# A change to a kernel

A Trainium2 kernel in raw Bass. Each change is traced through the code before it is run; then its result is given, and at the end why.

## The inputs

From the reference program:

~~~python
D_MODEL = 1024
BATCH = 1
SEQ = 256
DEPTH = 1
D_MIX = D_MODEL
SC_WIDTH = D_MIX // 4
SC_GROUPS = 4
SC_KERNEL = 3
GDN_WIDTH = D_MIX // 2
GDN_HEADS = 4
GDN_HEAD_DIM = GDN_WIDTH // GDN_HEADS
GDN_CONV = 4
GDN_CHUNK = 64
SB_WIDTH = D_MIX - SC_WIDTH - GDN_WIDTH
SB_HEADS = 4
SB_HEAD_DIM = SB_WIDTH // SB_HEADS
SB_BLOCK = 128
D_FF = 256 * ((8 * D_MODEL // 3 + 255) // 256)
FFN_CONV = 3
NORM_EPS = 1e-6
SPLIT_SIZES = (SC_WIDTH, SC_WIDTH, SC_WIDTH,
               GDN_WIDTH, GDN_WIDTH, GDN_WIDTH, GDN_WIDTH, GDN_HEADS, GDN_HEADS,
               SB_WIDTH, SB_WIDTH, SB_WIDTH)
D_IN_PROJ = 3 * SC_WIDTH + 4 * GDN_WIDTH + 2 * GDN_HEADS + 3 * SB_WIDTH
HEAD_DIM = 64
N_DIFF_HEADS = D_MODEL // 256
DIFF_WIDTH = N_DIFF_HEADS * 2 * HEAD_DIM
N_NAT_HEADS = D_MODEL // 128
NAT_WIDTH = N_NAT_HEADS * HEAD_DIM
MIX_WIDTH = DIFF_WIDTH + NAT_WIDTH
GRID_W = 64
NAT_KH_MAX = 8
NAT_KW = 16
Q_BLOCK = 128
N_EXPERTS = 32
TOP_K = 4
D_FF_EXPERT = D_MODEL
MOE_BLOCK = 128
def setup_inputs(seed=0):
    out = dict(first_inputs(seed))
    for name, value in second_inputs(seed + 1).items():
        if name != "x":
            out[name + "_2"] = value
    return out
def setup_inputs(seed=0):
    import zlib
    import numpy as np
    out = dict(_drawn_inputs(seed))
    spreads = {}
    factors = {'g_post_mix_2': 2.681,
     'lam_k2_2': 8.0,
     'g_subln_2': 2.942,
     'nat_rpb_2': 5.052,
     'g_post_ffn_2': 8.0,
     'b1_2': 8.0,
     'b2_2': 8.0}
    for name, (base, spread) in spreads.items():
        noise = np.random.default_rng([zlib.crc32(name.encode()), seed]).standard_normal(out[name].shape)
        drawn = base * np.exp(spread * noise) if base else spread * noise
        out[name] = __import__('jax').numpy.asarray(drawn.astype(out[name].dtype))
    for name, factor in factors.items():
        out[name] = (out[name] * factor).astype(out[name].dtype)
    return out
~~~

## The kernel

This version passes the check below. Parts that the changes do not touch are left out, as marked.

~~~python
from contextlib import ExitStack
import numpy as np
import concourse.bass as bass
from concourse import mybir
F32 = mybir.dt.float32
I32 = mybir.dt.int32
BF16 = mybir.dt.bfloat16
F32R = mybir.dt.float32r
ALU = mybir.AluOpType
ACT = mybir.ActivationFunctionType
AX_X = mybir.AxisListType.X
P = 128
D = 1024
# ... lines 14 to 16 left out
DFF = 2816
# ... lines 18 to 22 left out
CAP = 32
EPS = 1e-6
# ... lines 25 to 40 stand in the diff
for _j in range(2, NE):
    EXPERT_PIECES += [(_j, r) for r in range(4)] + [(_j - 1, r) for r in ((5,) if _j == 2 else (4, 5))]
EXPERT_PIECES += [(NE - 1, 4), (NE - 1, 5)]
PLACE = {_piece: _n for _n, _piece in enumerate(EXPERT_PIECES)}
assert len(PLACE) == 6 * NE
CO, _at = {}, 0
for _n, _w in (("ident", P), ("ones", P), ("slot", P), ("before", P), ("count", NPMAX),
               ("rank", 2 * NE + 8), ("upto", P), ("same", P), ("after", P), ("level", 6 * GCH), ("eye", GCH), ("later", GCH),
               ("dist", 2 * L), ("window", 64)):
# ... lines 50 to 52 left out
NLASTING = 3 * P
NROUTING = CO["upto"][0]
VO, _at = {}, 0
for _n, _w in (("norm_mix", 8), ("norm_ffn", 8), ("pre_mix", 8), ("pre_ffn", 8), ("sconv", 6),
               ("gconv", 48), ("gnorm", 1), ("subln", 1), ("lam", 4), ("c", 8), ("ab", 64),
               ("alog", 4), ("dtb", 4), ("brt", NE), ("fconv", PUP * 12), ("router", KC * NE)):
    VO[_n] = (_at, _w)
    _at += _w
NVEC = _at
def first_block_and_moe(nc, consts, vecs, stream, bada, rows, natb, w1, w2, b1, b2, x, out):
    ctx = ExitStack()
    with ctx:
# ... lines 65 to 71 left out
        def S(name):
            if name not in sems:
                sems[name] = ctx.enter_context(nc.semaphore(name))
            return sems[name]
        NORMS = [1, 2, 3, "m", 4, "e"]
# ... lines 77 to 83 stand in the diff
                      "lamp nlam d_var d_scaled yd_lo stack mask lgs cnr perm cum_in"))
        STEPS = {engine: names.split() for engine, names in STEPS.items()}
# ... lines 86 to 88 left out
        def step(name):
            engine = engine_of(name)
            return S(engine), STEPS[engine].index(name) + 1
        def signal(name):
            engine = engine_of(name)
            signalled[engine].append(name)
            assert signalled[engine] == STEPS[engine][:len(signalled[engine])], name
            return S(engine), 1
# ... lines 97 to 99 left out
        def bank(b, n=1):
            return flat[:, 512 * b:512 * (b + n)]
        def three(ap, a):
            return ap.rearrange("p (a b) -> p a b", a=a)
        ring = three(at(0, NLOW * NPIECE), NLOW)
# ... lines 105 to 111 left out
        BC = VEC + NVEC
        EX = BC + 3072
        assert TOTAL - EX >= 5888 + 150
        WFIN, G1B, G2B = (at(BC + 1024 * i, 1024) for i in range(3))
# ... lines 116 to 118 left out
        def vec(name):
            o, w = VO[name]
            return at(VEC + o, w)
        ident, ones, before, after = const("ident"), const("ones"), const("before"), const("after")
# ... lines 123 to 144 left out
        MODC = small(32)
        GW1, GW2 = small(8), small(8)
# ... lines 147 to 172 left out
        SC = [W(6, 512), at(WORK + 6 * 1024 + 512, 512)]
# ... lines 174 to 190 left out
        def slot_of(n):
            s = n % NSLOT
            return ring[:, s, :] if s < NLOW else at((base + 4096, CST + NROUTING, SM + 248)[s - NLOW], NPIECE)
# ... lines 194 to 209 left out
        MAXPASS = L // CAP
# ... lines 211 to 218 left out
        PP, GP = (three(at(CST + CO[name][0], T * NPMAX), T) for name in ("before", "count"))
        assert CO["count"][0] + T * NPMAX <= NROUTING and CST + NROUTING + NPIECE <= BC + 2048
        OH, OHB = at(A8_AT, NPMAX), at(A8_AT + NPMAX, CAP // 2).bitcast(BF16)
        SEL = three(at(A8_AT + NPMAX + CAP // 2, T * CAP), T)
# ... lines 223 to 230 stand in the diff
        def wait_hi(eng, i, past_up=None):
            past_up = i > I_UP if past_up is None else past_up
            if not past_up and i in (0, I_UP):
                eng.wait_ge(S("hi_dve"), (0, I_UP).index(i) + 1)
# ... lines 235 to 240 left out
        def piece(eng, n):
            eng.wait_ge(S(f"slot{n % NSLOT1}_loaded"), 16 * taken(n))
            return ring[:, n % NSLOT1, :]
        def width_of(n):
            return 1024 * (2 * PUP - 4 * (PDN - 1)) if PIECE_OF[n] == ("dn", PDN - 1) else NPIECE
        def used(n):
            part, j = PIECE_OF[n]
# ... lines 248 to 255 left out
        def _(sp):
            sp.dma_start(X[:, 0, :], x[:, 0:D]).then_inc(S("x0_in"), 16)
            sp.dma_start(X[:, 1, :], x[:, D:2 * D]).then_inc(S("x1_in"), 16)
            sp.dma_start(at(CST, NLASTING), consts[:, 0:NLASTING]).then_inc(S("ident_in"), 16)
            sp.dma_start(at(VEC, NVEC), vecs).then_inc(S("vec_in"), 16)
            def load(n):
# ... lines 262 to 300 stand in the diff
            sp.wait_ge(*used(N_OF["in2", 5]))
            expert_piece(0, 2)
            expert_piece(1, 7)
            sp.wait_ge(S("sc_in"), 16)
            expert_piece(0, 4)
            sp.dma_start(B2, b2).then_inc(S("b_in"), 16)
            sp.wait_ge(*used(N_OF["out", 0]))
            expert_piece(0, 1)
            expert_piece(1, 6)
            sp.wait_ge(S("nat_ov"), 4)
            expert_piece(0, 5)
            sp.wait_ge(*used(N_OF["out", 1]))
            expert_piece(0, 0)
            expert_piece(0, 3)
            sp.wait_ge(S("logits"), 1)
            expert_piece(1, NLOW + 1)
            sp.wait_ge(S("h2r"), T)
            expert_piece(1, NLOW)
            sp.wait_ge(*step("cum_in"))
# ... lines 320 to 323 left out
            def released(last, r):
                if r < 3:
                    sp.wait_ge(S("wused"), 3 * last + r + 1)
                else:
                    sp.wait_ge(S(("w1", "w2_half", "w2")[r - 3]), last + 1)
            of_last, of_expert = None, None
            for n in range(NSLOT, 6 * NE):
# ... lines 331 to 333 left out
                turn = EXPERT_PIECES[n][0]
# ... lines 335 to 338 left out
            for t in range(T):
                sp.wait_ge(S("x5"), t + 1)
                sp.dma_start(out[:, 1024 * t:1024 * t + 1024], X[:, t, :]).then_inc(S("stored"), 16)
            sp.wait_ge(S("stored"), 32)
# ... lines 343 to 385 left out
        def split_columns(i, slot, hi, regions, norm=None, past_up=None, between=None):
            first = [len(regions) == 2 or j % 2 == 0 for j in range(len(regions))]
# ... lines 388 to 410 left out
        def in_regions(j):
            made = []
# ... lines 413 to 458 left out
        def _(pe):
            mm = nc.tensor.matmul
            def keep_busy(b, n, width):
                for _ in range(n):
                    mm(flat[:, 512 * b:512 * b + width], ident, at(CST, width), start=True, stop=True)
# ... lines 464 to 475 left out
            last.then_inc(*signal("ab"))
# ... lines 477 to 481 left out
            last.then_inc(*signal("ab_sum"))
# ... lines 483 to 488 left out
            mm(flat[:, 2056:2064], same, A8, start=True, stop=True).then_inc(*signal("gcol"))
# ... lines 490 to 493 left out
            last.then_inc(*signal("gb"))
# ... lines 495 to 500 left out
            last.then_inc(*signal("kk"))
# ... lines 502 to 507 left out
            last.then_inc(*signal("krow"))
# ... lines 509 to 514 left out
            last.then_inc(*signal("xi_t"))
# ... lines 516 to 562 left out
            last.then_inc(*signal("vrow"))
# ... lines 564 to 567 left out
            last.then_inc(*signal("qsum"))
# ... lines 569 to 594 left out
            last.then_inc(*signal("uw"))
# ... lines 596 to 602 left out
            last.then_inc(*signal("b0"))
# ... lines 604 to 606 left out
            last.then_inc(*signal("a12"))
# ... lines 608 to 610 left out
            last.then_inc(*signal("qq13"))
# ... lines 612 to 640 left out
            last.then_inc(*signal("qq2"))
            in_hi(6, 1, 2)
            pe.wait_ge(*step("a1"))
            states(1, S1, A1T).then_inc(*signal("s2"))
            pe.wait_ge(*step("qq13_in"))
            through(1, S1).then_inc(*signal("o0"))
# ... lines 647 to 649 left out
            states(2, S2, A2T).then_inc(*signal("s3"))
# ... lines 651 to 681 left out
            def turn_gated(t):
                pe.wait_ge(S("og"), t + 1)
                for h in range(NH):
                    last = nc.tensor.transpose(flat[:, 1024 + 512 * t + 128 * h:1024 + 512 * t + 128 * h + 128],
                                               OG[:, 512 * t + 128 * h:512 * t + 128 * h + 128], ident)
# ... lines 687 to 693 stand in the diff
                        last = mm(bank(ADA_BANK[g])[32 * q:32 * q + 32], silc[:, k:k + 1].broadcast_to([P, 32]),
                                  wp[:, i, 512 * q:512 * q + 512], start=(k == 0), stop=(k == KC - 1))
                last.then_inc(S("ada"), 1)
            def picks(g, b):
                for k in range(4):
                    last = mm(flat[:, 512 * b + 4 * k:512 * b + 4 * k + 4], MODR[g][:, 128 * k:128 * k + 128], ident[:, 0:128:32],
                              start=True, stop=True)
                return last
            def gate_rows(i, b):
                for h in range(2):
                    q = 2 * i + h
                    last = mm(bank(b + h), ident[:, 32 * q:32 * q + 1].broadcast_to([P, P]), MODR[1 + i], start=True, stop=True)
                last.then_inc(S("gtb"), 1)
            def mo_rows(turn, t):
                j, wh = ((0, HI[1]), (1, HI[0]))[turn]
                wl = LO[N_OF["mo", j] % NSLOT1]
                pe.wait_ge(S("mo_w_hi"), turn + 1)
# ... lines 711 to 716 left out
                pe.wait_ge(S("mo_w_lo"), turn + 1)
# ... lines 718 to 745 left out
            pe.wait_ge(S("modr"), 1)
            picks(0, 6).then_inc(*signal("modc0"))
# ... lines 748 to 753 left out
            def up(j, i, slot, hi, norm=None, past_up=None, between=None):
                o = 512 * (4 + 2 * (j % 2))
                regions = [(flat[:, o + 256 * c:o + 256 * c + 256], slice(128 * c, 128 * c + 128), None) for c in range(4)]
                split_columns(i, slot, hi, regions, norm, past_up, between)[-1].then_inc(S("up"), 1)
# ... lines 758 to 761 left out
            for j in range(UPEEL):
                if j == 1:
                    pe.wait_ge(S("modr"), 2)
# ... lines 765 to 773 left out
            for j in range(PDN):
# ... lines 775 to 778 left out
                pe.wait_ge(S("gt"), min(2 * j + 2, PUP))
# ... lines 780 to 799 left out
            picks(1, 6).then_inc(*signal("modc1"))
            gate_rows(0, 4)
            ada(8)
            ada(9)
            pe.wait_ge(S("xw"), T)
# ... lines 805 to 810 stand in the diff
                    b, a0 = 4 + g % 3, 256 * (g % 2)
                    if j in (2, 5):
                        made.append((g, bank(b), slice(0, 512), g % 2, True, True))
                    else:
                        made += [(g, flat[:, 512 * b + 256 * c:512 * b + 256 * c + 256], slice(a0 + 128 * c, a0 + 128 * c + 128),
# ... lines 816 to 821 left out
            def in2_hi(j, r0, r1):
# ... lines 823 to 826 left out
                for g, o, cols, t, opens, closes in regions[r0:r1]:
                    if opens and g == 0:
                        pe.wait_ge(S("gtb_in"), 1)
# ... lines 830 to 838 left out
            def in2_lo(j, r0, r1):
                n = N_OF["in2", j]
                wl = three(LO[n % NSLOT1], KC)
                if r0 == 0:
                    pe.wait_ge(S("lo_ready"), SPLIT.index(n) + 1)
# ... lines 844 to 860 left out
            def turn(v):
# ... lines 862 to 880 left out
            def diff_turned():
# ... lines 882 to 886 left out
                last.then_inc(*signal("yd_turned"))
            def nat_apply(p):
# ... lines 889 to 891 left out
                for kt in range(T):
                    for i in range(2):
                        n = 2 * p + i
                        o = 3584 + 256 * (p % 2)
                        last = mm(flat[64 * i:64 * i + 64, o:o + 256], NV[:, 512 * kt + 64 * n:512 * kt + 64 * n + 64],
# ... lines 897 to 915 stand in the diff
            score_pair(2)
# ... lines 917 to 919 left out
            turn(0)
# ... lines 921 to 970 left out
            out_hi(1, 0, 3, 4)
# ... lines 972 to 978 stand in the diff
                pe.wait_ge(S(evacuated), 2 * 1 + T)
# ... lines 980 to 982 left out
            last.then_inc(*signal("lgp"))
# ... lines 984 to 986 left out
            pe.wait_ge(*step("stack"))
            for t in range(T):
                last = mm(flat[:, 2560 + 32 * t:2560 + 32 * t + 32], LP[:, 128 * t:128 * t + 128], STACK, start=True, stop=True)
            last.then_inc(*signal("lg"))
            for k in range(4, KC):
                last = nc.tensor.transpose(flat[:, 128 * k:128 * k + 128], HT[:, k, 0:128], ident)
            last.then_inc(S("h2r"), 1)
# ... lines 994 to 999 stand in the diff
            mm(flat[:, 3104:3136], ones, MASK[:, 0, :], start=False, stop=True)
            for t in range(T):
                mm(flat[0:32, 3136:3137], MASK[:, t, :], ones[:, 0:1], start=(t == 0), stop=(t == T - 1))
# ... lines 1003 to 1012 stand in the diff
              .then_inc(*signal("posrow"))
# ... lines 1014 to 1024 left out
            pe.wait_ge(S("h2r_in"), 2)
# ... lines 1026 to 1030 left out
            mm(flat[0:1, 2720:2721], CNR[0:32], ones[0:32, 0:1], start=True, stop=True).then_inc(*signal("cum"))
# ... lines 1032 to 1034 left out
            pe.wait_ge(S("oh"), 1)
            for t in range(T):
# ... lines 1037 to 1042 stand in the diff
                    o = 1024 * t + 256 * q
                    last = mm(flat[:, o:o + 256], SGT[r, 128 * t:128 * t + 128], YS[r, :], start=False, stop=False,
                              skip_group_check=True)
                last.then_inc(S(signal), 1)
            def up1(loaded):
                for kk in range(4):
                    wp = loaded(kk)
                    for b in range(2):
                        for q in range(4):
                            last = mm(flat[32 * q:32 * q + 32, 2048:2560], XG[:, b, 32 * kk:32 * kk + 32],
                                      wp[:, 2048 * b + 512 * q:2048 * b + 512 * q + 512],
                                      start=(kk == 0 and b == 0), stop=(kk == 3 and b == 1))
                        if kk == 0 and b == 0:
                            for q in range(4):
                                mm(flat[32 * q:32 * q + 32, 2048:2560], OHB[0:3 * NE, :], B1P[0:3 * NE, 512 * q:512 * q + 512],
                                   start=False, stop=False)
# ... lines 1059 to 1068 stand in the diff
                                  wp[:, 1024 * (c % 4) + 256 * q:1024 * (c % 4) + 256 * q + 256],
                                  start=(c == 0), stop=(c == KC - 1))
                    if c == 3:
                        last.then_inc(S("w2_half"), 1)
                last.then_inc(S("w2"), 1)
            def up_pass(p, loaded):
# ... lines 1075 to 1081 left out
                gather_transpose()
                pe.wait_ge(S("act"), p + 1)
# ... lines 1084 to 1090 stand in the diff
                scatter(0, "scat_a")
                pe.wait_ge(S("sg"), p + 1)
                pe.wait_ge(S("xg"), made + 1)
                for t in range(T):
                    last = nc.tensor.transpose(flat[:, 3840 + 128 * t:3840 + 128 * t + 128], SG[:, t, :], ident)
                last.then_inc(S("sgtp"), 1)
# ... lines 1097 to 1103 stand in the diff
                    last = mm(flat[:, 512 + 128 * t:512 + 128 * t + 128], GATE4[:, t, :], ident, start=True, stop=True)
                last.then_inc(*signal("gtp"))
                pe.wait_ge(*step("gtt_in"))
                for t in range(T):
                    o = 2560 + NPMAX * t
                    last = mm(flat[:, o:o + NPMAX], GTT[0:32, 128 * t:128 * t + 128], OH[0:32], start=True, stop=True)
                last.then_inc(*signal("gp"))
# ... lines 1111 to 1117 left out
            def loader(j):
                def loaded(r):
                    n = PLACE[j, r]
                    s = n % NSLOT
                    pe.wait_ge(S(f"slot{s}_loaded"), 16 * (slot_base[s] + n // NSLOT + 1))
                    return slot_of(n)
                return loaded
            def passes_of(j):
                return (pe.value_load(passes[0:1, j:j + 1], min_val=0, max_val=NPMAX - 1),
                        pe.value_load(passes[0:1, j + NE:j + NE + 1], min_val=1, max_val=MAXPASS))
# ... lines 1128 to 1136 stand in the diff
            downs(0, first, turns, first + turns)
            first, turns = passes_of(1)
            ups(1, first, turns)
            for j in range(2, NE):
# ... lines 1141 to 1143 left out
                first, turns = next_first, next_turns
# ... lines 1145 to 1153 left out
            def link(ins):
                n[0] += 1
                ins.then_inc(S(name), 1)
                eng.wait_ge(S(name), n[0])
            return link
        def table_of(func, to=1):
# ... lines 1160 to 1168 left out
        def act_rstd(i):
            a = nc.scalar
            act_square(i)
            a.wait_ge(S("rinv"), ROOTS.index(i) + 1)
# ... lines 1173 to 1193 left out
        def w_hi(eng, i):
            n = SPLIT[i]
            slot = piece(eng, n)
# ... lines 1197 to 1199 left out
            if eng is nc.vector:
                eng.tensor_copy(HI[i % 2], slot).then_inc(S("hi_dve"), 1)
            else:
                w = width_of(n)
                eng.activation(HI[i % 2][:, 0:w], slot[:, 0:w], ACT.Copy).then_inc(S("hi_act"), 1)
        def w_lo(i):
            v, s, w = nc.vector, SPLIT[i] % NSLOT1, width_of(SPLIT[i])
            wait_hi(v, i)
            v.tensor_tensor(LO[s][:, 0:w], ring[:, s, 0:w], HI[i % 2][:, 0:w].bitcast(F32), ALU.subtract).then_inc(S("lo_ready"), 1)
        def rows_hi(n, dst, signal):
            a = nc.scalar
            a.activation(dst, piece(a, n), ACT.Copy).then_inc(S(signal), 1)
        def rows_lo(n, hi, ready, turn, signal):
            v, s = nc.vector, n % NSLOT1
            v.wait_ge(S(ready), turn)
            v.tensor_tensor(LO[s], ring[:, s, :], hi.bitcast(F32), ALU.subtract).then_inc(S(signal), 1)
        def dve_rstd(link, i):
# ... lines 1217 to 1220 left out
            v.wait_ge(S("rstd"), ROOTS.index(i) + 1)
# ... lines 1222 to 1250 left out
        def _(a):
# ... lines 1252 to 1256 left out
            f(three(HI[0], KC)[:, :, 256:512], three(piece(a, SPLIT[0]), KC)[:, :, 256:512], ACT.Copy).then_inc(S("hi0_act"), 1)
            a.wait_ge(*step("ab"))
# ... lines 1259 to 1286 left out
            a.wait_ge(*step("gb"))
# ... lines 1288 to 1290 left out
            f(silc, vec("c"), ACT.Silu).then_inc(*signal("silc"))
# ... lines 1292 to 1295 left out
            a.wait_ge(*step("krow"))
# ... lines 1297 to 1304 left out
            a.wait_ge(*step("xi_t"))
# ... lines 1306 to 1319 left out
            a.wait_ge(*step("vrow"))
# ... lines 1321 to 1335 left out
            a.wait_ge(*step("uw"))
# ... lines 1337 to 1390 left out
            for j in range(PUP):
                a.wait_ge(S("up"), j + 1)
# ... lines 1393 to 1411 left out
            a.wait_ge(S("rinv"), ROOTS.index(3) + 1)
# ... lines 1413 to 1453 left out
            a.wait_ge(*step("lams"))
# ... lines 1455 to 1493 left out
            a.wait_ge(*step("yd_turned"))
# ... lines 1495 to 1518 left out
            def root(norm, t):
                a.wait_ge(S("rinv"), ROOTS.index((norm, t)) + 1)
# ... lines 1521 to 1545 left out
            a.wait_ge(*step("lgp"))
            f(LP, flat[:, 2048:2304], ACT.Copy).then_inc(*signal("lgp_in"))
            table_of(ACT.Exp)
            for t in range(T):
                a.wait_ge(S("h2r"), t + 1)
                f(H2R[:, t, :], bank(2 * t, 2), ACT.Copy).then_inc(S("h2r_in"), 1)
            a.wait_ge(*step("lgs"))
            f(EE, EE, ACT.Exp).then_inc(*signal("ee"))
            a.wait_ge(*step("pmt"))
# ... lines 1555 to 1565 left out
            def ups(j, kept, limit=MAXPASS):
                first, turns = passes_of(j, limit)
                with a.Fori(0, turns) as r:
# ... lines 1569 to 1576 left out
                    f(kept[:, bass.ds(256 * r, 256)], flat[:, 3328:3584], ACT.Copy).then_inc(S("at_kept"), 1)
            def downs(j):
                first, turns = passes_of(j, MAXPASS)
                with a.Fori(0, turns) as r:
                    p = first + r
                    a.wait_ge(S("sgtp"), p + 1)
                    a.wait_ge(S("scat"), p + 1)
                    f(SGT, flat[:, 3840:4096], ACT.Copy).then_inc(S("sgt_in"), 1)
                    a.wait_ge(S("w2"), p + 1)
                    f(YS, flat[:, 2816:3072], ACT.Copy).then_inc(S("y_in"), 1)
            ups(0, ATALL)
            a.wait_ge(*step("gtp"))
# ... lines 1589 to 1595 left out
                downs(2 * i + 2)
            downs(NE - 1)
# ... lines 1598 to 1603 stand in the diff
        @block.vector
        def _(v):
            link = linked(v, "dve_chain")
            tt, ts, stt = v.tensor_tensor, v.tensor_scalar, v.scalar_tensor_tensor
# ... lines 1608 to 1610 left out
            stt(XN[:, 1, :], X[:, 1, :], 1.0, X[:, 1, :], ALU.mult, ALU.mult, accum_out=ssq[:, 1:2]).then_inc(S("ssq"), 1)
            dve_rstd(link, 1)
            v.wait_ge(S("vec_in"), 16)
            link(v.tensor_copy(WAB[:, :, 0:8], three(vec("ab"), KC)))
# ... lines 1615 to 1618 left out
            v.tensor_copy(three(HI[0], KC)[:, :, 0:256], three(piece(v, SPLIT[0]), KC)[:, :, 0:256]).then_inc(S("hi_dve"), 1)
# ... lines 1620 to 1622 left out
            ab = flat[:, 2560:2576].rearrange("p (t c) -> p t c", t=T)
            v.wait_ge(*step("ab_sum"))
# ... lines 1625 to 1634 left out
            stt(three(A8, T), three(u8, T), -1.0, ea4.unsqueeze(1).broadcast_to([P, T, 4]), ALU.mult, ALU.mult).then_inc(*signal("a8"))
            v.wait_ge(*step("gcol"))
# ... lines 1637 to 1659 left out
            gb = flat[:, 3072:4096].rearrange("p (m c) -> p m c", m=M8)
# ... lines 1661 to 1665 left out
            v.wait_ge(*step("kk"))
# ... lines 1667 to 1698 left out
            v.wait_ge(*step("qsum"))
# ... lines 1700 to 1712 left out
            v.wait_ge(*step("a12"))
# ... lines 1714 to 1716 left out
            v.wait_ge(*step("qq13"))
# ... lines 1718 to 1723 left out
            v.wait_ge(*step("qq2"))
# ... lines 1725 to 1759 left out
            def modulation(g):
                v.wait_ge(S("bada_in"), 16 * (g + 1))
                v.wait_ge(S("ada"), 4 * g + 4)
                tt(MODR[g], MODR[g], bank(ADA_BANK[g]), ALU.add).then_inc(S("modr"), 1)
            def moved(b, j0, n, to):
                picked = flat[:, 512 * b:512 * b + 16].rearrange("p (k j) -> p j k", j=4)[:, j0:j0 + n]
                link(v.tensor_copy(MODC[:, to:to + 4 * n].rearrange("p (j k) -> p j k", j=n), picked))
# ... lines 1767 to 1769 left out
            for hp in range(2):
                s1, s2 = three(SB1[hp], 2), three(SB2[hp], 2)
# ... lines 1772 to 1776 left out
            for hp in range(2):
                s2 = three(SB2[hp], 2)
                v.wait_ge(S("sb_tail"), hp + 1)
                tt(s2, s2, banks_of(hp), ALU.add).then_inc(S("sb_lb"), 1)
            for hp in range(2):
                s2 = three(SB2[hp], 2)
                v.wait_ge(S("sb_exped"), hp + 1)
                tt(s2[:, :, 0:128], s2[:, :, 0:128], mask, ALU.mult)
                tt(s2[:, :, 256:384], s2[:, :, 256:384], mask, ALU.mult).then_inc(S("sb_a"), 1)
# ... lines 1786 to 1791 left out
            v.wait_ge(*step("modc0"))
# ... lines 1793 to 1836 left out
            v.wait_ge(*step("modc1"))
            moved(6, 2, 2, 16)
            v.wait_ge(S("rows_in"), 16)
            v.wait_ge(S("gtb"), 1)
            tt(G1B, G1B, bank(4, 2), ALU.mult).then_inc(S("gtb_in"), 1)
# ... lines 1842 to 1846 left out
            v.wait_ge(S("rstd"), ROOTS.index(3) + 1)
# ... lines 1848 to 1853 left out
            for t in range(T):
                stt(X[:, t, :], X[:, t, :], ROOT4[:, t:t + 1], WFIN, ALU.mult, ALU.mult).then_inc(S("x3"), 1)
# ... lines 1856 to 1867 left out
            modulation(2)
            b1_rest(1, 2 * NE)
# ... lines 1870 to 1880 stand in the diff
            v.wait_ge(*step("nlam"))
            nb = NB.rearrange("p (r w) -> p r w", w=64)
# ... lines 1883 to 1886 left out
            def softmax(u):
                s = SC[u % 2]
                s3 = three(s, T)
# ... lines 1890 to 1895 left out
                if u < 8:
                    slope = 2.0 ** (-8.0 * (u // 2 + 1) / NH)
                    stt(s, const("dist"), -slope, z, ALU.mult, ALU.add).then_inc(S("sc_in"), 1)
# ... lines 1899 to 1902 left out
                v.tensor_reduce(nmx[:, 2 * (u % 2):2 * (u % 2) + 2], s3, AX_X, ALU.max, negate=True).then_inc(S("nmax"), 1)
            def weigh(u):
# ... lines 1905 to 1907 left out
                s3 = three(SC[u % 2], T)
# ... lines 1909 to 1981 left out
            def by_gate(i, banks, gate):
                hs = slice(512 * (i % 2), 512 * (i % 2) + 512)
                tt(XN[:, i // 2, hs], bank(banks[i]), gate[:, hs], ALU.mult).then_inc(S("by_gate"), 1)
# ... lines 1985 to 1987 left out
            def residual_half(i):
                t, hs = i // 2, slice(512 * (i % 2), 512 * (i % 2) + 512)
                stt(X[:, t, hs], XN[:, t, hs], rstd[:, t:t + 1], X[:, t, hs], ALU.mult, ALU.add).then_inc(S("x4"), 1)
# ... lines 1991 to 1996 left out
            v.wait_ge(S("rstd"), ROOTS.index(("m", 0)) + 1)
            v.wait_ge(S("by_gate"), 2)
# ... lines 1999 to 2001 left out
            by_gate(2, OUT_BANKS, G1B)
            v.wait_ge(S("ssq"), squares_m + 4)
            inverse(1)
            by_gate(3, OUT_BANKS, G1B)
            v.wait_ge(S("rstd"), ROOTS.index(("m", 1)) + 1)
# ... lines 2007 to 2012 stand in the diff
            for t in range(T):
                v.wait_ge(S("rstd"), ROOTS.index((4, t)) + 1)
                v.wait_ge(S("x4"), 2 * t + 2)
                ts(XN[:, t, :], X[:, t, :], rstd[:, t:t + 1], None, ALU.mult).then_inc(S("xn"), 1)
            for t in range(T):
                v.wait_ge(S("xT"), 4 * 3 + 2 * t + 1)
                for k in range(4):
                    last = ts(HT[:, k, 128 * t:128 * t + 128], flat[:, 1024 * t + 128 * k:1024 * t + 128 * k + 128],
                              GW2[:, k:k + 1], MODC[:, 16 + k:17 + k], ALU.mult, ALU.add)
                last.then_inc(S("hT_dve"), 1)
            v.tensor_reduce(STACK, ident.rearrange("p (q e) -> p e q", q=4), AX_X, ALU.add).then_inc(*signal("stack"))
            v.wait_ge(*step("stack"))
# ... lines 2025 to 2030 stand in the diff
            link(v.tensor_copy(LX[:, :, 0:32], LG))
# ... lines 2032 to 2039 left out
            v.wait_ge(*step("pos"))
# ... lines 2041 to 2052 left out
            slot = const("slot")
# ... lines 2054 to 2059 left out
            v.wait_ge(*step("posrow"))
# ... lines 2061 to 2066 left out
            stt(OH[0:32], count, CCE[0:32], OH[0:32], ALU.is_ge, ALU.mult).then_inc(S("oh"), 1)
# ... lines 2068 to 2071 left out
            v.wait_ge(*step("cum"))
# ... lines 2073 to 2077 left out
            v.tensor_copy(passes[0:1, 64:65], flat[0:1, 2720:2721]).then_inc(*signal("cum_in"))
            v.wait_ge(*step("pp"))
# ... lines 2080 to 2092 left out
            def bias_row(p):
                v.tensor_copy(OHB[0:3 * NE, :], OH[0:3 * NE, bass.ds(p, 1)].broadcast_to([3 * NE, CAP])).then_inc(S("ohb"), 1)
# ... lines 2095 to 2098 left out
            def swiglu(p):
# ... lines 2100 to 2104 left out
                stt(LIN, LIN, 1.0, GLU, ALU.add, ALU.mult).then_inc(S("hid"), 1)
# ... lines 2106 to 2114 left out
            def ups(j):
                first, turns = passes_of(j, MAXPASS)
# ... lines 2117 to 2122 left out
            def downs(j, kept, limit=MAXPASS):
                first, turns = passes_of(j, limit)
                with v.Fori(0, turns) as r:
# ... lines 2126 to 2128 left out
                    v.tensor_copy(AT, kept[:, bass.ds(256 * r, 256)]).then_inc(S("at_in"), 1)
# ... lines 2130 to 2132 left out
            v.wait_ge(*step("gp"))
# ... lines 2134 to 2137 left out
            with v.Fori(0, NE // 2 - 1) as i:
                ups(2 * i + 2)
                downs(2 * i + 1, ATALL)
# ... lines 2141 to 2146 stand in the diff
            v.wait_ge(S("ssq"), SQUARES["e"])
            s4 = ssq.rearrange("p (t h) -> p t h", t=T)
# ... lines 2149 to 2155 stand in the diff
                stt(X[:, t, :], XN[:, t, :], rstd[:, t:t + 1], X[:, t, :], ALU.mult, ALU.add).then_inc(S("x5"), 1)
def _constants():
    c = np.zeros((P, NCONST), np.float32)
    i, j = np.arange(P)[:, None], np.arange(P)[None, :]
# ... lines 2160 to 2190 left out
def _layout(inputs):
# ... lines 2192 to 2194 left out
    vec = np.zeros((P, NVEC), np.float32)
# ... lines 2196 to 2223 left out
    order = np.concatenate([sl(768 + 512, 512), sl(768 + 1024, 512), sl(768, 512), sl(2824, 512), sl(2824 + 512, 256),
                            sl(768 + 1536, 512), sl(0, 768)], 1)
    ada = g["w_ada_2"][0].reshape(4, 2, P, 3, 2048).transpose(3, 0, 2, 1, 4).reshape(-1, P, NPIECE)
    mo = np.concatenate([g["w_mix_out"][0][256:768], g["w_mix_out"][0][0:256], g["w_mix_out"][0][768:1024]])
    up = g["w_ffn_up"][0].reshape(D, 2, PUP, 256).transpose(0, 2, 1, 3).reshape(D, 2 * DFF)
# ... lines 2229 to 2236 stand in the diff
    dr = (r[None, :] - r[:, None]) + 7
    dc = np.clip(c[None, :] - c[:, None], -15, 15) + 15
    nb = g["nat_rpb_2"][0][:, dr[:, None, :, None], dc[None, :, None, :]].reshape(8, T, P, L)
    w1 = g["w1_2"][0].reshape(NE, 4, 2, P, 4, 256, 2).transpose(0, 1, 3, 2, 4, 6, 5).reshape(NE * 4, P, NPIECE)
    w2 = g["w2_2"][0].reshape(NE, 2, 4, P, 1024).transpose(0, 1, 3, 2, 4).reshape(NE * 2, P, NPIECE)
# ... lines 2242 to 2260 left out
~~~

## The check

Each version is built for the chip and then run in the instruction-level simulator with its race detector on. The run must end, and the outputs must be finite and agree with the reference within bounds. A version can fail by a data race, a semaphore race, a deadlock, NaN or inf, wrong values, a read of memory that it has not written, or a refusal by the build. The simulator fills memory that was never written with NaN and refuses most reads of bytes that still belong to an earlier tile.

## Change 1, to the kernel above

~~~diff
--- before.py
+++ after.py
@@ -25,16 +25,23 @@
 BIG = 1.0e30
 NPIECE = 4096
 PIN, PADA, PMO, PUP, PDN, PIN2, POUT = 7, 12, 2, 11, 6, 6, 2
+NSLOT1, NLOW, NSLOT = 4, 8, 11
+IN_SLOT = (
+    "inp0 inp4 mo0 up0 up4 up8 dn1 dn3 dn5 ada11 in24",
+    "inp1 inp5 ada2 ada5 up1 up5 up9 dn2 ada9 in21 out0",
+    "inp2 inp6 mo1 ada7 up3 up7 dn0 dn4 ada10 in22 in25",
+    "inp3 ada1 ada4 up2 up6 up10 in20 in23 out1")
+SIDE = (0, 3, 6, 8)
+PIECES = [(_part, _j) for _part, _count in (("inp", PIN), ("ada", PADA), ("mo", PMO), ("up", PUP), ("dn", PDN), ("in2", PIN2), ("out", POUT))
+          for _j in range(_count)]
 N_OF = {}
-for _part, _ns in (("inp", range(PIN)), ("ada", (7, 9, 11, 13, 15, 17, 19, 14, 37, 34, 36, 41)), ("mo", (8, 10)),
-                   ("up", (12, 21, 23, 18, 16, 25, 27, 22, 20, 29, 31)), ("dn", (26, 24, 33, 28, 30, 32)),
-                   ("in2", (35, 40, 38, 39, 44, 42)), ("out", (45, 43))):
-    for _j, _n in enumerate(_ns):
-        N_OF[_part, _j] = _n
+for _s, _names in enumerate(IN_SLOT):
+    for _i, _name in enumerate(_names.split()):
+        _piece, = [(_part, _j) for _part, _j in PIECES if f"{_part}{_j}" == _name]
+        N_OF[_piece] = NSLOT1 * _i + _s
 PIECE_OF = {_n: _piece for _piece, _n in N_OF.items()}
-NSTREAM = len(N_OF)
-assert sorted(PIECE_OF) == list(range(NSTREAM))
-NSLOT1, NLOW, NSLOT = 4, 8, 11
+ROW_OF = {_piece: _i for _i, _piece in enumerate(PIECES)}
+assert len(PIECE_OF) + len(SIDE) == len(PIECES)
 NPMAX = 64
 NE = 32
 EXPERT_PIECES = [(0, r) for r in range(6)] + [(1, r) for r in range(5)]
@@ -77,7 +84,7 @@
         SQUARES = dict(zip(NORMS, np.cumsum([T, T, 2 * T, 4, 4, 4]).tolist()))
         ROOTS = [1, 2, 3, ("m", 0), ("m", 1), (4, 0), (4, 1), "e"]
         STEPS = dict(
-            pe_step=("ab ab_sum gcol gb kk krow xi_t vrow qsum at uw b0 a12 qq13 qq2 s2 o0 s3 o modc0 modc1 modc2 lams yd_turned lgp lg pos pmt posrow cum pp gtp gp"),
+            pe_step=("ab ab_sum gcol gb kk krow xi_t vrow qsum at uw b0 a12 qq13 qq2 s2 o0 s3 o modc0 modc1 lams yd_turned modc2 lgp lg pos pmt posrow cum pp gtp gp"),
             act_step=("ab_in e_gates gl decays ksilu silc dt krow_in vsilu xi_in sk_root qsilu q_squares vrow_in "
                       "uw_in s1 s2_in s3_in o_squares o_root elam d_root yd_hi lgp_in ee gtt_in"),
             dve_step=("wab gu a8 egl dt_arg scales xit qs atm qe a1 qq13_in a2 qq2_in o_var sc_prod "
@@ -223,8 +230,9 @@
         passes = ctx.enter_context(nc.sbuf_tensor("passes", [1, 72 + 2 * NE], I32))
         H2R = XN
         LP, STACK, GATE4 = XN[:, 0, 0:256], AT[:, 0:NE], three(AT, T)
-        slot_base = [len([n for n in range(NSTREAM) if n % NSLOT1 == s]) if s < NSLOT1 else 0 for s in range(NSLOT)]
+        slot_base = [len(names.split()) for names in IN_SLOT] + [0] * (NSLOT - NSLOT1 - 1) + [len(SIDE)]
         block = ctx.enter_context(nc.Block())
+        LAST_SLOT = (6 * NE - 1) % NSLOT
         def taken(n, slots=NSLOT1):
             return n // slots + 1
         I_UP = SPLIT.index(N_OF["up", 0])
@@ -262,39 +270,60 @@
                 if n >= NSLOT1:
                     sp.wait_ge(*used(n - NSLOT1))
                 w = width_of(n)
-                sp.dma_start(ring[:, n % NSLOT1, 0:w], stream[n][:, 0:w]).then_inc(S(f"slot{n % NSLOT1}_loaded"), 16)
+                sp.dma_start(ring[:, n % NSLOT1, 0:w], stream[ROW_OF[PIECE_OF[n]]][:, 0:w]).then_inc(S(f"slot{n % NSLOT1}_loaded"), 16)
+            def load_aside(j):
+                turn = SIDE.index(j)
+                if turn:
+                    sp.wait_ge(S("ada"), SIDE[turn - 1] + 1)
+                sp.dma_start(slot_of(NSLOT - 1), stream[ROW_OF["ada", j]]).then_inc(S(f"slot{NSLOT - 1}_loaded"), 16)
             load(N_OF["inp", 0])
             sp.dma_start(at(CST + NLASTING, NCONST - NLASTING), consts[:, NLASTING:]).then_inc(S("const_in"), 16)
             for j in range(1, 5):
                 load(N_OF["inp", j])
             sp.wait_ge(S("xT"), 4)
             sp.dma_start(MODR[0], bada[:, 0:512]).then_inc(S("bada_in"), 16)
-            for piece_ in (("inp", 5), ("inp", 6), ("ada", 0), ("mo", 0), ("ada", 1), ("ada", 2), ("mo", 1), ("ada", 3), ("ada", 4),
-                           ("up", 0), ("ada", 5), ("ada", 6), ("ada", 7)):
+            load(N_OF["inp", 5])
+            load_aside(0)
+            for piece_ in (("inp", 6), ("ada", 1), ("mo", 0), ("ada", 2)):
                 load(N_OF[piece_])
-            load(N_OF["up", 1])
+            load_aside(3)
+            for piece_ in (("mo", 1), ("ada", 4), ("ada", 5)):
+                load(N_OF[piece_])
+            load_aside(6)
+            for piece_ in (("up", 0), ("up", 2), ("ada", 7), ("up", 1)):
+                load(N_OF[piece_])
             sp.dma_start(MODR[1], bada[:, 512:1024]).then_inc(S("bada_in"), 16)
             sp.dma_start(at(BC, 3072), rows).then_inc(S("rows_in"), 16)
-            for j in range(2, PUP):
+            for j in (3, 4):
                 load(N_OF["up", j])
-            for piece_ in (("dn", 0), ("dn", 1), ("dn", 2), ("in2", 0), ("dn", 4), ("dn", 3), ("ada", 8), ("dn", 5)):
+            load_aside(8)
+            for j in range(5, PUP):
+                load(N_OF["up", j])
+            for piece_ in (("dn", 0), ("dn", 1), ("dn", 2), ("in2", 0), ("dn", 4), ("dn", 3), ("ada", 9), ("dn", 5)):
                 load(N_OF[piece_])
             sp.wait_ge(S("gt"), PUP)
             for part in range(3):
                 sp.dma_start(B1[NE * part:NE * part + NE, :], b1).then_inc(S("b1_in"), 16)
-            for piece_ in (("ada", 9), ("ada", 10)):
+            for piece_ in (("ada", 10), ("ada", 11)):
                 load(N_OF[piece_])
             sp.dma_start(MODR[2], bada[:, 1024:1536]).then_inc(S("bada_in"), 16)
-            for piece_ in (("ada", 11), ("in2", 1), ("in2", 2)):
+            for piece_ in (("in2", 1), ("in2", 2)):
                 load(N_OF[piece_])
             sp.dma_start(NB, natb).then_inc(S("natb_in"), 16)
-            for piece_ in (("out", 0), ("in2", 3), ("in2", 4)):
+            for piece_ in (("in2", 4), ("in2", 3), ("out", 0)):
                 load(N_OF[piece_])
+            sp.wait_ge(S("ada"), SIDE[-1] + 1)
             sp.dma_start(slot_of(NSLOT - 1), w2[2:3].rearrange("a p n -> (a p) n")).then_inc(S(f"slot{NSLOT - 1}_loaded"), 16)
             for piece_ in (("in2", 5), ("out", 1)):
                 load(N_OF[piece_])
             def expert_piece(e, n):
                 r = EXPERT_PIECES[n][1]
+                if n == 6 * NE - 1:
+                    for c in (0, NPIECE // 2):
+                        sp.dma_start(slot_of(n)[:, c:c + NPIECE // 2],
+                                     w2[bass.ds(2 * e + r - 4, 1), :, c:c + NPIECE // 2].rearrange("a p n -> (a p) n"))\
+                          .then_inc(S(f"slot{n % NSLOT}_loaded"), 16)
+                    return
                 src = w1[bass.ds(4 * e + r, 1)] if r < 4 else w2[bass.ds(2 * e + r - 4, 1)]
                 sp.dma_start(slot_of(n), src.rearrange("a p n -> (a p) n"))\
                   .then_inc(S(f"slot{n % NSLOT}_loaded"), 16)
@@ -687,7 +716,11 @@
                 last.then_inc(S("y_turned"), 1)
             def ada(j):
                 g = j // 4
-                wp = piece(pe, N_OF["ada", j]).rearrange("p (k c) -> p k c", k=2)
+                if j in SIDE:
+                    pe.wait_ge(S(f"slot{NSLOT - 1}_loaded"), 16 * (SIDE.index(j) + 1))
+                    wp = slot_of(NSLOT - 1).rearrange("p (k c) -> p k c", k=2)
+                else:
+                    wp = piece(pe, N_OF["ada", j]).rearrange("p (k c) -> p k c", k=2)
                 for i in range(2):
                     k = 2 * (j % 4) + i
                     for q in range(4):
@@ -805,6 +838,7 @@
             keep_busy(0, 1, NLASTING)
             pe_norm(3)
             ada(10)
+            ada(11)
             def in2_regions(j):
                 made = []
                 for g in (2 * j, 2 * j + 1):
@@ -897,19 +931,14 @@
                                   PT[i][:, 256 * kt:256 * kt + 256], start=(kt == 0), stop=(kt == T - 1))
                 last.then_inc(S("nat_ov"), 1)
             in2_hi(0, 0, 4)
-            ada(11)
             in2_lo(0, 0, 4)
             in2_hi(1, 0, 2)
-            pe.wait_ge(S("modr"), 3)
-            picks(2, 1).then_inc(*signal("modc2"))
-            gate_rows(1, 2)
             pe.wait_ge(*step("lamp"))
             mm(flat[:, 0:2], ones[0:64, :], lam2[0:64, 0:2], start=True, stop=True).then_inc(*signal("lams"))
             in2_hi(1, 2, 4)
             in2_lo(1, 0, 4)
             in2_hi(2, 0, 1)
             pe.wait_ge(*step("nlam"))
-            pe.wait_ge(S("gtb_in"), 2)
             pe.wait_ge(S("proj2_in"), 4)
             score_pair(0)
             in2_hi(2, 1, 2)
@@ -972,7 +1001,11 @@
             out_lo(1, 0)
             out_hi(1, 1, 2, 4)
             out_lo(1, 1)
-            keep_busy(7, 6, NLASTING)
+            pe.wait_ge(S("modr"), 3)
+            pe.wait_ge(S("by_gate"), 2)
+            picks(2, 5).then_inc(*signal("modc2"))
+            keep_busy(7, 3, NLASTING)
+            gate_rows(1, 6)
             pe_norm_by_tile()
             wr = three(vec("router"), KC)
             for b, evacuated in enumerate(("hT_dve", "hT_act")):
@@ -994,6 +1027,7 @@
             for k in range(KC):
                 last = nc.tensor.transpose(flat[:, 1024 + 128 * k:1024 + 128 * k + 128], HT[:, k, 128:256], ident)
             last.then_inc(S("h2r"), 1)
+            pe.wait_ge(S("gtb_in"), 2)
             pe.wait_ge(*step("mask"))
             mm(flat[:, 3072:3104], before, MASK[:, 0, :], start=True, stop=True)
             mm(flat[:, 3104:3136], before, MASK[:, 1, :], start=True, stop=False)
@@ -1003,10 +1037,13 @@
             for t in range(T):
                 last = mm(flat[0:32, 3137:3137 + NE], ones[:, 0:32], MASK[:, t, :], start=(t == 0), stop=(t == T - 1))
             last.then_inc(*signal("pos"))
+            pe.wait_ge(S("h2r_in"), 1)
+            keep_busy(0, 1, NLASTING)
             pe.wait_ge(S("pm"), 1)
             for t in range(T):
                 last = nc.tensor.transpose(flat[0:32, 3840 + 128 * t:3840 + 128 * t + 128], PM[:, t, :], ident)
             last.then_inc(*signal("pmt"))
+            keep_busy(0, 1, NLASTING)
             pe.wait_ge(*step("cnr"))
             mm(flat[0:32, 2560:2592], POS[0:32].broadcast_to([32, 32]), ident[0:32, 0:32], start=True, stop=True)
             mm(flat[0:32, 2592:2624], CNR[0:32].broadcast_to([32, 32]), ident[0:32, 0:32], start=True, stop=True)\
@@ -1037,6 +1074,7 @@
                 o = NPMAX * t
                 last = mm(flat[:, o:o + NPMAX], PMT[0:32, 128 * t:128 * t + 128], OH[0:32], start=True, stop=True)
             last.then_inc(*signal("pp"))
+            keep_busy(1, 1, NLASTING)
             def scatter(turn, signal):
                 for q, t in ((0, turn), (2, turn), (1, 1 - turn), (3, 1 - turn)):
                     r = slice(32 * q, 32 * q + 32)
@@ -1059,10 +1097,12 @@
                     if kk < 3:
                         last.then_inc(S("wused"), 1)
                 last.then_inc(S("w1"), 1)
-            def down1(loaded):
+            def down1(loaded, half):
                 for c in range(KC):
                     if c % 4 == 0:
                         wp = loaded(4 + c // 4)
+                    if half is not None and c == 6:
+                        half()
                     for q in range(4):
                         last = mm(flat[32 * q:32 * q + 32, 2816:3072],
                                   AT[:, 128 * (c % 2) + 32 * (c // 2):128 * (c % 2) + 32 * (c // 2) + 32],
@@ -1084,7 +1124,7 @@
                 for b in range(2):
                     last = nc.tensor.transpose(flat[:, 3328 + 128 * b:3328 + 128 * b + 128], LIN[:, 128 * b:128 * b + 128], ident)
                 last.then_inc(S("at"), 1)
-            def down_pass(p, made, loaded):
+            def down_pass(p, made, loaded, half):
                 pe.wait_ge(S("y_in"), p + 1)
                 pe.wait_ge(S("sgt_in"), p + 1)
                 pe.wait_ge(S("b2_in"), 4)
@@ -1097,7 +1137,7 @@
                 pe.wait_ge(S("scat_a"), p + 1)
                 scatter(1, "scat")
                 pe.wait_ge(S("at_in"), p + 1)
-                down1(loaded)
+                down1(loaded, half)
             def gates():
                 pe.wait_ge(S("gate"), 1)
                 for t in range(T):
@@ -1128,9 +1168,12 @@
             def ups(j, first, turns):
                 with pe.Fori(0, turns) as r:
                     up_pass(first + r, loader(j))
+            def last_half():
+                keep_busy(4, 2, NLASTING)
+                pe.wait_ge(S(f"slot{LAST_SLOT}_loaded"), 16 * (slot_base[LAST_SLOT] + (6 * NE - 1) // NSLOT + 2))
             def downs(j, first, turns, made):
                 with pe.Fori(0, turns) as r:
-                    down_pass(first + r, made, loader(j))
+                    down_pass(first + r, made, loader(j), last_half if j == NE - 1 else None)
             first, turns = passes_of(0)
             ups(0, first, turns)
             gates()
@@ -1598,6 +1641,8 @@
             table_of(ACT.Sqrt)
             a.wait_ge(S("scat"), n_passes + 1)
             for i in range(4):
+                if i == 3:
+                    a.wait_ge(S("by_gate"), 5)
                 f(bank(4 + i), bank(i), ACT.Square, accum_out=ssq[:, i:i + 1]).then_inc(S("ssq"), 1)
             a.wait_ge(S("rinv"), ROOTS.index("e") + 1)
             f(rstd, mean, ACT.Sqrt).then_inc(S("rstd"), 1)
@@ -1870,11 +1915,6 @@
             w_lo(i_in2 + 1)
             b1_part(1, 2 * NE)
             w_lo(i_in2 + 2)
-            v.wait_ge(*step("modc2"))
-            moved(1, 0, 2, 24)
-            stt(GW2, MODC[:, 24:32], 1.0, vec("pre_ffn"), ALU.add, ALU.mult)
-            v.wait_ge(S("gtb"), 2)
-            tt(G2B, G2B, bank(2, 2), ALU.mult).then_inc(S("gtb_in"), 1)
             v.wait_ge(*step("elam"))
             link(tt(nlam, lam2[:, 3:4], lam2[:, 2:3], ALU.subtract))
             ts(nlam, nlam, -0.2, None, ALU.add).then_inc(*signal("nlam"))
@@ -2007,6 +2047,9 @@
             v.wait_ge(S("by_gate"), 4)
             residual_half(2)
             residual_half(3)
+            v.wait_ge(*step("modc2"))
+            moved(5, 0, 2, 24)
+            link(stt(GW2, MODC[:, 24:32], 1.0, vec("pre_ffn"), ALU.add, ALU.mult))
             for t in range(T):
                 v.wait_ge(S("ssq"), squares_4 + 2 * t + 2)
                 inverse(t)
@@ -2025,6 +2068,8 @@
             v.tensor_copy(OHB[0:3 * NE, :], STACK[0:3 * NE, 0:1].broadcast_to([3 * NE, CAP])).then_inc(S("ohb"), 1)
             v.memset(IR[:, :, 4:8], -3.0e38)
             link(v.memset(LX[:, :, 32:36], -3.0e38))
+            v.wait_ge(S("gtb"), 2)
+            tt(G2B, G2B, bank(6, 2), ALU.mult).then_inc(S("gtb_in"), 1)
             v.wait_ge(*step("lg"))
             tt(LG, three(flat[:, 2560:2624], T), vec("brt").unsqueeze(1).broadcast_to([P, T, NE]), ALU.add).then_inc(S("logits"), 1)
             v.wait_ge(S("logits"), 1)
@@ -2141,6 +2186,8 @@
                 ups(2 * i + 3)
                 downs(2 * i + 2, ATLIGHT, LIGHTPASS)
             downs(NE - 1, ATALL)
+            v.wait_ge(S("scat"), v.value_load(passes[0:1, 64:65], min_val=NE, max_val=NPMAX - 1) + 1)
+            by_gate(3, (0, 1, 2, 3), G2B)
             for i in range(3):
                 v.wait_ge(S("ssq"), SQUARES["e"] - 3 + i)
                 by_gate(i, (0, 1, 2, 3), G2B)
@@ -2149,7 +2196,6 @@
             link(tt(mean.unsqueeze(2), s4[:, :, 0:1], s4[:, :, 1:2], ALU.add))
             link(ts(mean, mean, 1.0 / D, EPS, ALU.mult, ALU.add))
             v.reciprocal(mean, mean).then_inc(S("rinv"), 1)
-            by_gate(3, (0, 1, 2, 3), G2B)
             v.wait_ge(S("rstd"), ROOTS.index("e") + 1)
             v.wait_ge(S("by_gate"), 8)
             for t in range(T):
@@ -2229,8 +2275,7 @@
     down = np.concatenate([g["w_ffn_down"][0], np.zeros((256, D), np.float32)])
     parts = dict(inp=by_columns(order), ada=ada, mo=by_rows(mo), up=by_columns(up), dn=by_rows(down), in2=by_columns(g["w_in_2"][0]),
                  out=by_rows(g["w_out_2"][0]))
-    stream = np.stack([parts[part][j] for part, j in (PIECE_OF[n] for n in range(NSTREAM))])
-    assert stream.shape[0] == NSTREAM
+    stream = np.stack([parts[part][j] for part, j in PIECES])
     bada = np.broadcast_to(g["b_ada_2"][0].reshape(3, 4, 1, 512).transpose(1, 2, 0, 3), (4, 32, 3, 512))
     rows = np.stack([g["w_norm_final"], g["g_post_mix_2"][0], g["g_post_ffn_2"][0]]).reshape(1, 3072)
     r, c = np.arange(4), np.arange(64)
~~~

### Trace

1. Hunks in order.
- Constants: `IN_SLOT`, `SIDE`, `PIECES` rebuild `N_OF`; `NSTREAM` goes, `ROW_OF` comes.
- `STEPS`: `modc2` moves behind `yd_turned`.
- `slot_base` becomes per-slot name counts plus 4 for slot 10; `LAST_SLOT` is new.
- SP: `load` indexes by `ROW_OF`; `load_aside` puts ada0, 3, 6, 8 into slot 10; load order changes; piece 191 becomes two DMAs.
- PE `ada`: reads slot 10 for `SIDE`; `ada(11)` moves up.
- PE: old `picks(2, 1)`, `gate_rows(1, 2)` and the `gtb_in` wait go; new `picks(2, 5)`, `gate_rows(1, 6)` after the out projection; `gtb_in` is waited before the mask matmuls.
- PE: `keep_busy` on banks 0, 0, 1; `down1` gets `half`; `last_half` uses bank 4.
- ACT: the fourth final Square waits `by_gate` 5.
- DVE: the modulation tail moves; final `by_gate(3)` moves first.
- Host: `stream` stacks `PIECES`.

2. Slot map. Lists have 11, 11, 11, 9 names, so 42, and 42 + 4 = 46 = len(PIECES); the assert holds. Slot 0 carries n = 0, 4, 8 ... 40 (inp0, inp4, mo0, up0, up4, up8, dn1, dn3, dn5, ada11, in24). Slot 3 carries inp3=3, ada1=7, ada4=11, up2=15, up6=19, up10=23, in20=27, in23=31, out1=35. Does SP issue every slot's loads in that order? Slot 0: ..., dn1, dn3, dn5, ada11, in24, yes. Slot 1: inp5, ada2, ada5, up1, up5, up9, dn2, ada9, in21, out0, yes. Slot 2: inp6, mo1, ada7, up3, up7, dn0, dn4, ada10, in22, in25, yes. Slot 3 likewise. `taken(n)` = n // 4 + 1 therefore counts correctly.

3. Can SP stall for ever? `load_aside(3)` waits ada >= 1, `load_aside(6)` waits ada >= 4 before up0 is loaded. PE needs `modr` 1, thus ada 0 to 3, for `picks(0, 6)` before any `up`, so the wait does not depend on up0. up2 (15) waits ada4, up1 (17) waits ada5; PE needs `modr` 2 before up(1), so ada 4 to 7 precede it. `load_aside(8)` waits ada >= 7, also before up(1). Late: ada9 (33) waits dn2, ada10 (34) waits dn4, ada11 (36) waits dn5, in24 waits ada11, in23 waits in20, out0 waits in21. No cycle appears in the printed lines; the placements of the early `ada` calls are left out.

4. Slot 10 counts. PE waits 16, 32, 48, 64 for ada0, 3, 6, 8; each aside after the first waits for the previous `ada`, which itself waited for its load. The w2 row 2 load waits ada >= 9. `EXPERT_PIECES[10]` is (1, 4), w2 row 2; the loader waits 16 * (4 + 0 + 1) = 80. One DMA in flight at a time: sound. Whether bytes from `SM + 248` are idle as early as ada0 depends on the left-out layout; not decided here.

5. Moved modulation. DVE's `modulation(2)` still stands before the `nlam` code. With the old `modr` 3 wait gone from before `lams`, could a later PE write hit the ada bank while DVE reads it? `lams` uses bank 0, which `keep_busy(0, 1, NLASTING)` also writes just before `ada(10)`, within group 2's accumulation, so bank 0 is not that bank. in2 uses banks 4 to 6. The scores follow `pe.wait_ge(*step("nlam"))`, and DVE signals that after `modulation(2)`. Closed for the printed banks.

6. New `picks(2, 5)` waits `modr` 3 and `by_gate` 2; the bank numbers in `OUT_BANKS` are left out. DVE `moved(5, 0, 2, 24)` reads bank 5 before it signals `stack`; PE waits `stack` before `lg` writes 2560. `gate_rows(1, 6)` fills 3072 to 4095; DVE multiplies `bank(6, 2)` after `gtb` 2, and PE waits `gtb_in` 2 before mask matmul 3072. `GW2` is linked before `xn`, hence before the transposes that DVE and ACT scale. The step order modc1, lams, yd_turned, modc2, lgp matches the code.

7. `keep_busy`. The first bank 0 call waits `h2r_in` 1, after ACT copied `bank(0, 2)`; the second comes before `pp` reuses bank 0. The bank 1 call needs the same copy, already waited. All read `at(CST, 384)`, which is `NLASTING`; slot 9 starts at `NROUTING`, later. Bank 4 in `last_half` holds the up output of expert 31; that has become `kept` and `AT` before `at_in`, so it is free.

8. Final tail. `SQUARES["e"]` = 2+2+4+4+4+4 = 20. DVE waits `scat`, then `by_gate(3)` raises `by_gate` from 4 to 5 reading bank 3 while ACT squares banks 0 to 2. ACT waits 5 before bank 3. `by_gate(0)` waits ssq 17, `by_gate(1)` 18, `by_gate(2)` 19; the sum reaches 8. No collision and no cycle.

9. Last expert piece. n = 191 is (31, 5), slot 191 % 11 = 4, `slot_base[4]` = 0, 191 // 11 = 17. Earlier loads in slot 4 bring the semaphore to 16 * 17 = 272. SP now issues two DMAs back to back, columns 0 to 2047 and 2048 to 4095, both with `.then_inc(S(f"slot{n % NSLOT}_loaded"), 16)` and no wait between them. The final value is 304. PE at c = 4 calls `loaded(5)`, which waits 16 * (0 + 17 + 1) = 288, and then c = 4 and 5 read columns 0 to 2047. At c = 6 `last_half` waits 16 * (17 + 2) = 304, which covers both halves.

10. Which increments can meet 288? Does issue on one SP queue make the first DMA's 16 come first? The Trainium skill (DMA: Bandwidth & Descriptors) states that each DMA's 16 is a sum of separate +1 writes from up to 16 engines finishing independently, that completion is not FIFO per issuing engine, and that two in-flight DMAs sharing one semaphore can pass the lower threshold before the first has landed. With k = 16, 15 engines of the first half plus one early engine of the second give 288 with part of the first half missing. Per engine the strongly ordered write keeps that engine's order, but nothing orders across the 16. So the wait at 288 can be met by increments of either DMA.

11. Does anything else shelter that read? `last_half` comes only after c = 4 and 5, so it is too late. The code elsewhere keeps such loads apart: `x0_in` and `x1_in` are separate, and step 4's slot 10 has one load in flight. The three `b1_in` loads share a semaphore; their wait is left out.

12. Weighing. The shared semaphore of the two halves of piece 191, waited at its middle value 288, is a definite semaphore race by the skill's rule, present on any run that reaches expert 31. The stale data it allows would be a data race second. The slot 10 bytes at `SM + 248` are a possible earlier overlap that the printed lines do not settle. Banks, counts and load order otherwise close. The forecast is a semaphore race at the wait in `loaded(5)`; a pass would need the checker to treat the two DMAs of one queue as finishing in order.

Verdict before the run: it fails with a semaphore race (chance of passing: 30 in 100).

### Result

The version failed with a semaphore race.

~~~text
SemaphoreRace: PE (I-11447) waits for semaphore $126 slot4_loaded >= 288, which can be met by SP (I-3080) (incremented it to 288) and also by SP (I-3085) (incremented it to 304): on hardware the wait may pass after either.
~~~

## Trying a fix

Steps 9 and 10 found this: PE's wait for slot4_loaded >= 288 can be met by SP's I-3080 or I-3085, the two halves of piece 191. A separate count for columns 2048 to 4095 is one repair; a wait on SP between the halves would give up their overlap.

~~~diff
--- before.py
+++ after.py
@@ -320,8 +320,8 @@
                 r = EXPERT_PIECES[n][1]
                 if n == 6 * NE - 1:
-                    for c in (0, NPIECE // 2):
+                    for c, loaded_name in ((0, f"slot{LAST_SLOT}_loaded"), (NPIECE // 2, f"slot{LAST_SLOT}_tail")):
                         sp.dma_start(slot_of(n)[:, c:c + NPIECE // 2],
                                      w2[bass.ds(2 * e + r - 4, 1), :, c:c + NPIECE // 2].rearrange("a p n -> (a p) n"))\
-                          .then_inc(S(f"slot{n % NSLOT}_loaded"), 16)
+                          .then_inc(S(loaded_name), 16)
                     return
                 src = w1[bass.ds(4 * e + r, 1)] if r < 4 else w2[bass.ds(2 * e + r - 4, 1)]
@@ -1171,5 +1171,5 @@
             def last_half():
                 keep_busy(4, 2, NLASTING)
-                pe.wait_ge(S(f"slot{LAST_SLOT}_loaded"), 16 * (slot_base[LAST_SLOT] + (6 * NE - 1) // NSLOT + 2))
+                pe.wait_ge(S(f"slot{LAST_SLOT}_tail"), 16)
             def downs(j, first, turns, made):
                 with pe.Fori(0, turns) as r:
~~~

The first half alone now raises slot4_loaded from 272 to 288, and the second alone raises slot4_tail to 16, so each wait has one source. Repeated turns of the last expert find 16 still reached, because nothing lowers it. One more semaphore is needed, and the total is not printed. The early use of slot 10 at SM + 248 and the left-out bank numbers could still hide a second fault. A pass is likely. Chance of passing: 80 in 100.

The patched version passed the check.

The patched version passed, so its run bears out that the race lay between the two halves of piece 191; it was not run on a chip. The patch cures the fault and gives up only one more semaphore: both loads stay in flight together, and PE can still start on columns 0 to 2047 before the rest has landed. The pass raised no objection to slot 10 or to the left-out banks, which proves no hunk alone.

## Why change 1 failed

The deciding rule is in the Trainium skill's DMA page: only a DMA's full 16 says that its data has landed, and two DMAs in flight on one semaphore can fill each other's count. Before the change piece 191 was a single DMA, so the value that `loader` waits for was the last one its slot reached. That page reports stale reads from this pattern on trn2, so a chip could read stale w2 columns; not run here.

The trace in hindsight. The forecast was right. Steps 9 and 10 decided it and hold: 191 = 17 * 11 + 4 and `slot_base[4]` = 0 recount correctly. Step 5 rested partly on the left-out bank list `ADA_BANK`, step 6 on the left-out `OUT_BANKS`, and step 3 left the early `ada` calls open. The doubt of step 4 about bytes at `SM + 248`, and the moved modulation, stay as they were in the patched version, so the simulator's check does not object to them; that settles nothing about a chip. The `b1_in` loads of step 11 likewise stand unchanged in the patched version.

To carry over. When one load is split into two DMAs so that compute can start on the first part, check whether both raise the same semaphore while a wait asks for the value between them; if so, and both can be in flight before that wait has passed, give each part its own semaphore, since issue order on one queue does not order their increments. A wait for the full count of both parts, or a second part issued only after the first has landed, is also sound.
